# A change to a kernel

A Trainium2 kernel in raw Bass. Each change is traced through the code before it is run; then its result is given, and at the end why.

## The inputs

From the reference program:

~~~python
D_MODEL = 1024
BATCH = 1
SEQ = 512
DEPTH = 1
DEC_BATCH = 8
DEC_SEQ = 4
PAST_LEN = 2048
PAGE_SIZE = 128
H_A = 8
NOPE_DIM = 64
ROPE_DIM = 32
V_DIM = 64
Q_LORA = 768
KV_LORA = 256
MLA_THETA = 10000.0
H_B = 8
HD_B = 64
ROT_B = HD_B // 4
ROPE_THETA = 500000.0
DILATIONS = ((128, 1), (512, 4), (2048, 16))
WIN_MAX = 2048
BAND_BLOCK = 128
Q_BLOCK = 128
D_FF = -(-8 * D_MODEL // (3 * 256)) * 256
PLE_DIM = 256
EPS = 1e-6
NEG_INF = -1e30
B_WIDTH = H_B * HD_B
_A_END = Q_LORA + KV_LORA + ROPE_DIM
SPLIT_POINTS = (Q_LORA, Q_LORA + KV_LORA, _A_END, _A_END + B_WIDTH, _A_END + 2 * B_WIDTH)
IN_WIDTH = _A_END + 3 * B_WIDTH
MIX_WIDTH = H_A * V_DIM + H_B * HD_B
kernel_name = 'hybrid_mla_dilated_swa_decoder_step'
_drawn_inputs = setup_inputs
def setup_inputs(seed: int = 0) -> dict:
    key = jax.random.key(seed)
    keys = list(jax.random.split(key, 40))
    f32 = jnp.float32
    def nrm(shape, scale=1.0):
        return jax.random.normal(keys.pop(), shape, f32) * scale
    def gain(n):
        return 1.0 + 0.05 * jax.random.normal(keys.pop(), (DEPTH, n), f32)
    def dense(i, o):
        return nrm((DEPTH, i, o), i ** -0.5)
    n_pages = PAST_LEN // PAGE_SIZE
    n_used = DEC_BATCH * n_pages
    n_pool = n_used + max(1, n_used // 4)
    win_buf = min(WIN_MAX, PAST_LEN)
    page_table = jax.random.permutation(keys.pop(), n_pool)[:n_used].reshape(DEC_BATCH, n_pages).astype(jnp.int32)
    return {
        'x_prompt': nrm((BATCH, SEQ, D_MODEL)),
        'x_sample': nrm((DEC_BATCH, DEC_SEQ, D_MODEL)),
        'cache_latent': nrm((DEPTH, n_pool, PAGE_SIZE, KV_LORA)),
        'cache_krope': nrm((DEPTH, n_pool, PAGE_SIZE, ROPE_DIM)),
        'cache_swa_k': nrm((DEPTH, DEC_BATCH, win_buf, H_B, HD_B)),
        'cache_swa_v': nrm((DEPTH, DEC_BATCH, win_buf, H_B, HD_B)),
        'page_table': page_table,
        'p_prompt': nrm((DEPTH, BATCH, SEQ, PLE_DIM)),
        'p_sample': nrm((DEPTH, DEC_BATCH, DEC_SEQ, PLE_DIM)),
        'g_attn': gain(D_MODEL),
        'w_in': dense(D_MODEL, IN_WIDTH),
        'g_qa': gain(Q_LORA),
        'w_qb': dense(Q_LORA, H_A * (NOPE_DIM + ROPE_DIM)),
        'g_kva': gain(KV_LORA),
        'w_kvb': dense(KV_LORA, H_A * (NOPE_DIM + V_DIM)),
        'g_qn': gain(NOPE_DIM),
        'g_qr': gain(ROPE_DIM),
        'g_kn': gain(NOPE_DIM),
        'g_kr': gain(ROPE_DIM),
        'g_qs': gain(HD_B),
        'g_ks': gain(HD_B),
        'g_oa': gain(H_A * V_DIM),
        'g_ob': gain(B_WIDTH),
        'w_o': dense(MIX_WIDTH, D_MODEL),
        'g_ffn': gain(D_MODEL),
        'w_gate': dense(D_MODEL, D_FF),
        'w_up': dense(D_MODEL, D_FF),
        'w_down': dense(D_FF, D_MODEL),
        'g_ple': gain(D_MODEL),
        'w_ple_gate': dense(D_MODEL, D_MODEL),
        'b_ple_gate': nrm((DEPTH, D_MODEL), 0.02),
        'w_ple_proj': dense(PLE_DIM, D_MODEL),
    }
def setup_inputs(seed=0):
    import zlib
    import numpy as np
    out = dict(_drawn_inputs(seed))
    spreads = {}
    factors = {'g_qr': 5.034, 'g_kn': 2.971, 'g_ple': 8.0, 'b_ple_gate': 52.78}
    for name, (base, spread) in spreads.items():
        noise = np.random.default_rng([zlib.crc32(name.encode()), seed]).standard_normal(out[name].shape)
        drawn = base * np.exp(spread * noise) if base else spread * noise
        out[name] = __import__('jax').numpy.asarray(drawn.astype(out[name].dtype))
    for name, factor in factors.items():
        out[name] = (out[name] * factor).astype(out[name].dtype)
    return out
~~~

## The kernel

This version passes the check below. Parts that the changes do not touch are left out, as marked.

~~~python
from contextlib import ExitStack
import concourse.bass as bass
from concourse import mybir
F32 = mybir.dt.float32
F32R = mybir.dt.float32r
I32 = mybir.dt.int32
ACT = mybir.ActivationFunctionType
ALU = mybir.AluOpType
AX = mybir.AxisListType
MAX_ALL = bass.bass_isa.ReduceOp.max
P = 128
D = 1024
KD = D // P
NP_ = 512
NB, NQ = 8, 4
NS = NB * NQ
T = NP_ + NS
HT = T // 2
H = 8
NOPE, ROPE, HQ = 64, 32, 96
QL, KVL = 768, 256
KQ, KC = QL // P, KVL // P
# ... lines 23 to 25 left out
HP = H // 2
# ... lines 27 to 30 left out
NEG = -1e30
# ... lines 32 to 35 left out
U_LAT, U_KR, U_QS, U_KS, U_VS, U_SP = 6, 8, 9, 13, 17, 23
# ... lines 37 to 51 left out
C_MA = 5 * P
Z_64, Z_32, Z_CQ, Z_LAT = (C_Z + 32 * i for i in range(4))
C_MB = C_MA + 512
C_CS = C_MB + 512
C_SS = C_CS + T
C_CQ = C_SS + T
# ... lines 58 to 64 stand in the diff
C_X = C_M8 + 8
C_E1 = C_X + 2 * P
C_E2 = C_E1 + 16
NC_ = C_E2 + 16
G_ATT, G_FFN, G_PLE, B_PLE, G_QA, G_KVA, G_QN, G_KN, G_QS, G_KS, G_OA, G_OB, G_EPS, G_QR, G_KR, G_EPS2, G_EPS3, NG = (
    0, 8, 16, 24, 32, 38, 40, 41, 42, 43, 44, 48, 52, 53, 54, 55, 56, 57)
# ... lines 71 to 77 left out
def build(nc, x, cst, gains, win, wqb, wk, wv, wkt, wo, wgu, wdn, wdn2, wpl, plt, pgt, pgl, ck, cv, pt,
          y, o_lat, o_kr, o_ks, o_vs, o_ck, o_cv):
    with ExitStack() as ctx:
# ... lines 81 to 104 left out
        QN, QR = aT[:, 0:HP, :], uT[:, U_SP:U_SP + 2, :]
# ... lines 106 to 113 left out
        kv1 = at("kv1", [P, H * T], o_b)
# ... lines 115 to 117 left out
        KN = kv2[:, 0:2048].rearrange("p (t n) -> p t n", n=512)
# ... lines 119 to 128 left out
        C = sb("C", [P, NC_])
        G = sb("G", [P, NG])
        wK = sb("wK", [P, KC, 512])
        wV = sb("wV", [P, KC, 512])
        sq = sb("sq", [P, 2, T])
        R = sb("R", [P, 2, T])
# ... lines 135 to 151 left out
        xs = sb("xs", [P, T])
# ... lines 153 to 163 left out
        ps = [ctx.enter_context(nc.psum_tensor(f"ps{i}", [P, 2, 512], F32)) for i in range(4)]
# ... lines 165 to 175 left out
        n_rc, n_bc = sem("norm_reciprocal"), sem("norm_spread")
        n_sq, n_squ, n_rt, n_out, n_rot, n_nc, n_rope = (sem(n) for n in (
# ... lines 178 to 204 left out
        def cm(off, rows=slice(0, P), n=P):
            return C[rows, off:off + n]
        FULL, MID = slice(0, P), slice(NOPE, HQ)
        groups = []
        def group(tiles, gain, n=None, z=None, w=T, rope=None, split=None, acc=False, nr=2, wcol=None, late=False):
            groups.append(dict(src=tiles, dst=tiles, rows=FULL, n=n, gain=gain, z=z, w=w, rope=rope, split=split, acc=acc,
                               nr=nr, wcol=wcol, late=late))
            return len(groups) - 1
# ... lines 213 to 216 left out
        g_kr = group([uT[:, U_KR, :]], G_KR, z=Z_32, rope=rope_a, nr=4, wcol=C_X)
        g_lat = group([uT[:, U_LAT + k, :] for k in range(KC)], G_KVA, z=Z_LAT, wcol=C_W + 2 * P)
        g_qs = [group([uT[:, U_QS + i, :]], G_QS, z=Z_64, rope=rope_b, wcol=C_W + i * P) for i in range(HP)]
        g_ks = [group([uT[:, U_KS + i, :]], G_KS, z=Z_64, rope=rope_b, wcol=C_W + (HP + i) * P) for i in range(HP)]
        g_cq = group([None] * KQ, None, z=Z_CQ, nr=0)
        g_qr = [group([QR[:, i, :]], G_QR, z=Z_32, rope=rope_a, nr=4, wcol=C_X + i * P) for i in range(2)]
        g_qn = [group([QN[:, i, :]], G_QN, z=Z_64, wcol=C_W + (HP + i) * P) for i in range(HP)]
        g_oa = group([aT[:, k, :] for k in range(HP)], G_OA, H * HD, split=(oHi, oLo))
        g_ob = group([aT[:, HP + k, :] for k in range(HP)], G_OB, H * HD, split=(oHi[:, HP:KD, :], oLo[:, HP:KD, :]))
        g_f = group([hT[:, k, :] for k in range(KD)], G_FFN, D, split=a_split, acc=True, late=True)
        g_p = group([hT[:, k, :] for k in range(KD)], G_PLE, D, split=a_split, acc=True, late=True)
        g_kn = [group([KN[:, i, :]], G_KN, z=Z_64, w=NP_, wcol=C_W + i * P) for i in range(HP)]
        packs = [[g_x], [g_kr, g_lat], g_qs + g_ks, [g_cq] + g_qr + g_qn, g_kn, [g_oa], [g_ob], [g_f], [g_p]]
        P_X, P_IN, P_S, P_QH, P_KH, P_OA, P_OB, P_F, P_P = range(len(packs))
        pack_of = {g: (p, t) for p, gs in enumerate(packs) for t, g in enumerate(gs)}
        roots = [P_IN, P_KH, P_S, P_QH, P_OA, P_OB, P_F, P_P]
        rt_no = {p: i + 1 for i, p in enumerate(roots)}
        sums_free = {P_IN: 0, P_KH: 0, P_S: rt_no[P_IN], P_QH: rt_no[P_S], P_OA: rt_no[P_QH],
                     P_OB: rt_no[P_OA], P_F: rt_no[P_OB], P_P: rt_no[P_F]}
        scaled = [g_kr, g_lat] + g_kn + g_qs + g_ks + g_qr + g_qn + [g_oa, g_ob, g_f, g_p]
        out_no = {g: i + 1 for i, g in enumerate(scaled)}
        root_free = {P_QH: out_no[g_lat], P_OA: out_no[g_qn[-1]], P_OB: out_no[g_ks[-1]],
                     P_F: out_no[g_oa], P_P: out_no[g_ob]}
        spread_no = {g: i + 1 for i, g in enumerate(g for g in scaled if groups[g]["z"] is not None)}
        turning = [g_kr] + g_qs + g_ks + g_qr
        rope_no = {g: i + 1 for i, g in enumerate(turning)}
        tiles_before = [sum(len(g["src"]) for g in groups[1:i]) for i in range(len(groups) + 1)]
        sums_before = [sum(1 if g["acc"] else len(g["src"]) for g in groups[1:i]) for i in range(len(groups) + 1)]
        accs_before = [sum(len(g["src"]) for g in groups[:i] if g["acc"]) for i in range(len(groups) + 1)]
        splits_before = [sum(len(g["src"]) for g in groups[:i] if g["split"]) for i in range(len(groups) + 1)]
        def spread_pair(g):
            return ps[3 - g_qn.index(g) % 2] if g in g_qn else ps[2] if g == g_qr[1] else ps[3]
        def rot_pair(g):
            return ps[g_qr.index(g)] if g in g_qr else ps[3]
        def row_of(g):
            p, t = pack_of[g]
            return sum(groups[x]["nr"] for x in packs[p][:t])
# ... lines 254 to 261 stand in the diff
            if k >= 2:
                nc.scalar.wait_ge(n_squ, k - 1)
            nc.scalar.activation(sq[:, k % 2, 0:q["w"]], q["src"][j], ACT.Square).then_inc(n_sq, 1)
        def norm_squares(g):
            for j in range(len(groups[g]["src"])):
                norm_square(g, j)
        def acc_square(g, j, m=0):
# ... lines 269 to 272 left out
            src = hT[:, bass.ds(m + j, 1), :].rearrange("p t n -> p (t n)")
            nc.scalar.activation(sq[:, j % 2, :], src, ACT.Square).then_inc(n_sq, 1)
        def acc_clear(g):
            nc.vector.memset(R[:, 1 - pack_of[g][0] % 2, :], 0.0).then_inc(n_clr, 1)
        def dve_accumulate(g, j, m=0):
            acc = R[:, 1 - pack_of[g][0] % 2, :]
            nc.vector.wait_ge(n_clr, [x for x in range(len(groups)) if groups[x]["acc"]].index(g) + 1)
            nc.vector.wait_ge(n_acc, m + (accs_before[g] + j))
            nc.vector.wait_ge(n_sq, m + (tiles_before[g] + j + 1))
            nc.vector.tensor_tensor(acc, sq[:, j % 2, :], acc, ALU.add).then_inc(n_acc, 1)
        def raw_hi(g, j):
            gc = groups[g]["gain"] + j
            if g == g_x:
                nc.scalar.wait_ge(s_x[j // 2], 16)
            nc.scalar.activation(aHi[:, j, :], hT[:, j, :], ACT.Copy, scale=G[:, gc:gc + 1]).then_inc(n_hi, 1)
        def raw_lo(g, j):
            gc = groups[g]["gain"] + j
            nc.vector.wait_ge(n_hi, splits_before[g] + j + 1)
            nc.vector.scalar_tensor_tensor(out=aLo[:, j, :], in0=hT[:, j, :], scalar=G[:, gc:gc + 1], in1=aHi[:, j, :].bitcast(F32),
                                           op0=ALU.mult, op1=ALU.subtract).then_inc(n_lo, 1)
        def norm_root(p):
            g, w, rows = packs[p][-1], groups[packs[p][-1]]["w"], sum_rows(p)
            if p == P_KH:
                nc.scalar.wait_ge(kn_s, HP)
            else:
                nc.scalar.wait_ge(n_squ, sums_before[g + 1])
            if p in root_free:
# ... lines 300 to 308 stand in the diff
                k = splits_before[g] + j
                nc.scalar.wait_ge(n_tmp, k + 1 - KD)
                nc.scalar.activation(q["split"][0][:, j, :], tmp[:, k % 2, :], ACT.Copy).then_inc(n_hi, 1)
        def sqrt_table():
            nc.scalar.activation(warm[:, :], G[:, G_EPS:G_EPS + 1], ACT.Sqrt)
        def act_norm_split(p, between=None):
            if not groups[packs[p][0]]["acc"]:
                norm_squares(packs[p][0])
# ... lines 317 to 319 left out
            act_hi(packs[p][0])
        def dve_lo(g, j):
            q = groups[g]
# ... lines 323 to 332 left out
            nc.vector.wait_ge(w_hi, i + (u + 1))
            nc.vector.tensor_tensor(wLo[:, u % 2, 0:width], ring[:, u % 2, 0:width], wHi[:, u % 2, 0:width].bitcast(F32),
                                    ALU.subtract).then_inc(w_lo, 1)
        def sum_ones(g):
            q, p = groups[g], pack_of[g][0]
            out = sum_rows(p)
# ... lines 339 to 353 stand in the diff
        def pe_norm(g):
            q, p = groups[g], pack_of[g][0]
            if q["acc"]:
                hw, out = q["w"] // 2, sum_rows(p)
                nc.tensor.wait_ge(n_rt, sums_free[p])
                nc.tensor.wait_ge(n_acc, accs_before[g + 1])
                for a in range(2):
                    last = nc.tensor.matmul(ps[2][out, a, 0:hw], sum_ones(g), R[:, 1 - p % 2, a * hw:(a + 1) * hw],
                                            start=True, stop=True)
                last.then_inc(n_squ, 1)
                return
            for j in range(len(q["src"])):
# ... lines 366 to 376 stand in the diff
            nc.tensor.wait_ge(n_out, out_no[g])
            for a in range(2):
                last = nc.tensor.matmul(rot_pair(g)[:, a, 0:HT], C[:, q["rope"][0]:q["rope"][0] + P],
                                        q["dst"][0][:, a * HT:(a + 1) * HT], start=True, stop=True)
            last.then_inc(n_rot, 1)
        def pool_cos(g):
            q = groups[g]
            nc.gpsimd.wait_ge(n_out, out_no[g])
            if rope_no[g] > 1:
                nc.gpsimd.wait_ge(n_rope, rope_no[g] - 1)
            nc.gpsimd.tensor_tensor(tmp[:, 0, :], q["dst"][0], C[:, q["rope"][1]:q["rope"][1] + T],
                                    ALU.mult).then_inc(n_nc, 1)
        chain = dict(base=0, n=0)
        def link(ins):
            chain["n"] += 1
            ins.then_inc(dve, 1)
# ... lines 393 to 398 stand in the diff
            q, p = groups[g], pack_of[g][0]
            rows, w = q["rows"], q["w"]
            halves = lambda x: x.rearrange("p (a n) -> p a n", a=2)
            if q["z"] is None:
                nc.vector.wait_ge(n_rc, rt_no[p])
            else:
                nc.vector.wait_ge(n_bc, spread_no[g])
            for j, (src, dst) in enumerate(zip(q["src"], q["dst"])):
                gc = q["gain"] + (j if len(q["src"]) > 1 else 0)
                if q["split"]:
# ... lines 409 to 411 left out
                    nc.vector.scalar_tensor_tensor(out=tmp[:, k % 2, :], in0=src, scalar=G[rows, gc:gc + 1], in1=R[rows, p % 2, 0:w],
# ... lines 413 to 418 left out
                last = nc.vector.scalar_tensor_tensor(out=halves(dst), in0=halves(src), scalar=G[rows, gc:gc + 1], in1=spread_pair(g)[rows, :, 0:w // 2],
                                                      op0=ALU.mult, op1=ALU.mult)
            if q["split"]:
                dve_lo(g, len(q["src"]) - 1)
# ... lines 423 to 426 left out
        def dve_rope(g):
            q, i = groups[g], rope_no[g]
# ... lines 429 to 431 left out
            nc.vector.tensor_tensor(tmp[:, 1, :].rearrange("p (a n) -> p a n", a=2), rot_pair(g)[:, :, 0:HT],
                                    C[:, q["rope"][2]:q["rope"][2] + T].rearrange("p (a n) -> p a n", a=2),
# ... lines 434 to 437 left out
        def dve_norm_split(p, between=None):
            dve_recip(p)
            dve_scale(packs[p][0], between)
        def mm3(u, cols, pair, rows, x, i=0, k0=0, nk=KD, kw=P, step=0, parts=None, mid=None):
            if i is not None:
                nc.tensor.wait_ge(w_lo, i + (u + 1))
            hi, lo = wHi[:, u % 2, :], wLo[:, u % 2, :]
            for k in range(nk):
                if step:
                    nc.tensor.wait_ge(parts or n_lo, step + k)
                c = slice((k0 + k) * kw, (k0 + k) * kw + cols)
                for z, (w, xx) in enumerate(((hi, x[0]), (hi, x[1]), (lo, x[0]))):
                    for a in range(2):
                        ins = nc.tensor.matmul(pair[rows, a, 0:HT], w[:, c], xx[:, k, a * HT:(a + 1) * HT],
# ... lines 452 to 455 left out
        def sp_weight(u, src, i=0):
            if u >= 2:
                nc.sync.wait_ge(w_lo, i + (u - 1))
            nc.sync.dma_start(ring[:, u % 2, 0:src.shape[-1]], src).then_inc(w_in_[u % 2], 16)
        def sp_weight_loop(u0, n, src):
            pairs = src.rearrange("(f j) p n -> j f p n", j=2)
# ... lines 462 to 466 left out
        def own(h):
            return slice((h % 2) * HD, (h % 2) * HD + HD)
# ... lines 469 to 481 left out
        def _(sp):
            sp.dma_start(G[:, :], gains).then_inc(s_g, 16)
# ... lines 484 to 488 left out
            sp.dma_start(C[:, 0:C_MA], cst[:, 0:C_MA]).then_inc(s_c, 16)
            sp.dma_start(C[:, C_MA:], cst[:, C_MA:]).then_inc(s_c2, 16)
# ... lines 491 to 521 left out
            sp.wait_ge(a_pv, 2 * H)
# ... lines 523 to 526 left out
            sp.wait_ge(a_pv, 4 * H)
            load_win_k(0)
            sp.wait_ge(a_o, H)
# ... lines 530 to 559 left out
        def _(pool):
# ... lines 561 to 572 left out
            pool.tensor_tensor(xs[:, :], hT[:, 0, :], hT[:, 0, :], ALU.mult).then_inc(x_acc, 1)
            for k in range(1, KD):
# ... lines 575 to 580 left out
                pool.tensor_tensor(xs[:, :], xs[:, :], tmp[:, k % 2, :], ALU.add).then_inc(x_acc, 1)
# ... lines 582 to 589 left out
            pool.wait_ge(n_rope, rope_no[g_ks[-1]])
# ... lines 591 to 607 left out
        def _(act):
# ... lines 609 to 614 left out
            def key_copy(n):
# ... lines 616 to 620 left out
                act.activation(QR[:, n % 2, 0:NP_], KN[:, n, :], ACT.Square).then_inc(kn_q, 1)
            def vs_copy(t):
# ... lines 623 to 625 left out
                act.activation(vB[:, t, :] if t < 4 else vNew[0:NS, :], ps[3][0:n, t % 2, :], ACT.Copy,
                               scale=rT[0:n, t:t + 1]).then_inc(vs_ev, 1)
            def x_root():
                act.wait_ge(x_mm, 1)
                act.activation(rT[:, 0:4], ps[3][:, 0, 496:500], ACT.Sqrt, scale=1.0 / D, bias=G[:, G_EPS:G_EPS + 1])
                act.activation(rT[0:NS, 4:5], ps[3][0:NS, 0, 500:501], ACT.Sqrt, scale=1.0 / D,
                               bias=G[0:NS, G_EPS:G_EPS + 1]).then_inc(x_rt, 1)
# ... lines 633 to 656 left out
            for d in range(D_CQ, NIN):
# ... lines 658 to 661 left out
                act.activation(sq[:, k % 2, :].rearrange("p (a n) -> p a n", a=2), ps[d % 2][:, :, 0:HT], ACT.Square).then_inc(n_sq, 1)
                act.activation(cqHi[:, j, :].rearrange("p (a n) -> p a n", a=2), ps[d % 2][:, :, 0:HT], ACT.Copy,
                               scale=G[:, G_QA + j:G_QA + j + 1]).then_inc(cq_hi, 1)
# ... lines 665 to 667 left out
            for h in range(NQT):
                act.wait_ge(w_used, W_QB + h + 1)
                act.activation((QR[:, h, :] if h < 2 else QN[:, h - 2, :]).rearrange("p (a n) -> p a n", a=2),
                               ps[(NIN + h) % 2][:, :, 0:HT], ACT.Copy).then_inc(qb_ev, 1)
# ... lines 672 to 683 left out
            act.wait_ge(n_rope, rope_no[g_ks[-1]])
# ... lines 685 to 688 left out
            act.activation(rkN[:, :], rkN[:, :], ACT.Sqrt, scale=1.0 / NOPE, bias=G[0:NS, G_EPS:G_EPS + 1]).then_inc(k_rt, 1)
# ... lines 690 to 721 left out
            def key_root(b):
                act.wait_ge(k_ss, (b + 1) * NPG)
                act.activation(ssq[:, b % 2, :], ssq[:, b % 2, :], ACT.Sqrt, scale=1.0 / NOPE,
                               bias=G[:, G_EPS:G_EPS + 1]).then_inc(k_rt, 1)
# ... lines 726 to 728 left out
            def win_exps(b):
                act.activation(E[:, S_WIN:], S[:, S_WIN:], ACT.Exp, bias=nm[:, 1:2], accum_out=den[:, 1:2]).then_inc(m_e, 1)
            def scaled(b):
# ... lines 732 to 735 left out
                act.activation(On[:, KVL:], ps[3][:, 1, :], ACT.Copy, scale=rec[:, 1:2]).then_inc(m_on, 1)
# ... lines 737 to 751 left out
            act.activation(aT[:, 0:HP, NP_:T], ps[0][:, 0, 0:HP * NS].rearrange("p (c n) -> p c n", c=HP), ACT.Copy).then_inc(oa_ev, 1)
# ... lines 753 to 756 left out
            norm_root(P_OA)
# ... lines 758 to 760 left out
            norm_root(P_OB)
# ... lines 762 to 771 left out
            def act_ffn(w0, wd, tiles, width, before, after):
                def gate_up(f, j, nxt):
# ... lines 774 to 779 left out
                    act.activation(dst, sq[:, j, :], ACT.Copy).then_inc(h_hi, 1)
# ... lines 781 to 816 left out
            def act_ple(m, j, more):
                act.wait_ge(pl_rs, m + (j + 1))
                act.activation(tmp[:, j, :], tmp[:, j, :], ACT.Sigmoid, bias=G[:, bass.ds(m + (B_PLE + j), 1)]).then_inc(pl_act, 1)
                if more:
                    act_weight(W_PL + j + 2, PL_WIDE, m)
            with act.Fori(0, KD - 2, 2) as m:
                for j in range(2):
                    act_ple(m, j, True)
            for j in range(2):
                act_ple(KD - 2, j, False)
        @block.tensor
# ... lines 828 to 839 stand in the diff
                for t in range(5):
                    n = P if t < 4 else NS
                    last = mm(ps[3][0:n, 0, 496 + t:497 + t], xs[:, t * P:t * P + n], C[:, C_ONE:C_ONE + 1], start=True, stop=True)
                last.then_inc(x_mm, 1)
            def in_tile(d):
                if d >= 2:
# ... lines 846 to 848 left out
                mm3(W_IN + d, P, ps[d % 2], FULL, a_split, step=1 if d == 0 else 0, mid=pe_mid.get(d)).then_inc(w_used, 1)
            def query(h):
# ... lines 851 to 855 left out
                mm3(W_QB + h, P, ps[d % 2], FULL, (cqHi, cqLo), nk=KQ, step=0 if h else 1, parts=cq_lo,
# ... lines 857 to 867 left out
            def keys(n):
                if n < 2:
                    pe.wait_ge(vs_ev, n + 4)
                    pe.wait_ge(n_out, out_no[g_lat])
                    pe.wait_ge(s_wk, 32)
                else:
                    pe.wait_ge(k_ev, n - 1)
                for k in range(KC):
                    last = mm(ps[3][:, (n + 1) % 2, :], wK[:, k, n * P:(n + 1) * P], uT[:, U_LAT + k, 0:NP_],
                              start=(k == 0), stop=(k == KC - 1))
# ... lines 878 to 887 stand in the diff
                pe.wait_ge(k_ev, HP)
                pe.wait_ge(n_out, out_no[g_kn[n]] - 1)
                pe_spread(g_kn[n])
            heads_b = g_qs + g_ks
            def b_spread(i):
                if i == 0:
                    pe.wait_ge(n_out, out_no[g_kn[-1]])
                elif i == 1:
                    pe.wait_ge(n_out, out_no[heads_b[0]])
# ... lines 897 to 899 left out
            def b_rot(i):
                if i + 1 < len(heads_b):
                    pe.wait_ge(n_out, out_no[heads_b[i + 1]])
# ... lines 903 to 909 left out
            def lat_spread():
                pe.wait_ge(n_out, out_no[g_kr])
                pe_spread(g_lat)
            def kr_rot():
                pe.wait_ge(n_out, out_no[g_lat])
# ... lines 915 to 922 left out
            pe_post = {1: each((pe.wait_ge, s_c, 16), (pe_sum, g_kr)), 2: each((pe_sum, g_lat, 0)), 3: each((x_sum, P_IN), (pe_sum, g_lat, 1)), 4: x_mean, 5: kr_spread, 6: lat_spread,
# ... lines 924 to 927 left out
                       12: each((pe_sum, g_ks[0]), (key_sum, 2), (key_sum, 3)),
                       13: each((pe_sum, g_ks[1]), (key_spread, 0)), 14: each((pe_sum, g_ks[2]), (key_spread, 2)),
                       15: each((x_sum, P_S), (pe_sum, g_ks[3]))}
            pe_post.update({16: each((pe_sum, g_cq, 0))})
            pe_post.update({17 + i: each((pe_sum, g_cq, 1 + i), (b_spread, 1 + i)) for i in range(5)})
            pe_post.update({22: each((pe_sum, g_qr[0]), (b_spread, 6)), 23: each((pe_sum, g_qr[1]), (b_spread, 7)),
                            24: each((pe_sum, g_qn[0])), 25: each((pe_sum, g_qn[1]))})
# ... lines 935 to 938 left out
            def values_of(t):
                n = P if t < 4 else NS
                out = ps[1][:, t, :] if t < 2 else ps[0][:, t - 2, :] if t < 4 else ps[3][0:NS, 0, :]
                for k in range(KC):
                    last = mm(out, uT[:, U_LAT + k, t * P:t * P + n], (wV if t < 4 else wK)[:, k, :],
                              start=(k == 0), stop=(k == KC - 1))
                last.then_inc(v_mm, 1)
            pe_sum(g_qn[2])
# ... lines 947 to 949 left out
            x_sum(P_QH)
            pe_sum(g_qn[3])
# ... lines 952 to 954 left out
            pe.wait_ge(n_rr, rope_no[g_ks[-1]])
            values_of(4)
            for k in range(KC):
                last = pe.transpose(ps[3][0:NS, 1, k * P:(k + 1) * P], uT[:, U_LAT + k, NP_:T], cm(C_ID))
# ... lines 959 to 968 left out
            pe.wait_ge(n_out, out_no[g_qn[0]])
            pe_spread(g_qn[2])
            pe.wait_ge(n_out, out_no[g_qn[1]])
            pe_spread(g_qn[3])
            pe.wait_ge(n_rope, len(turning))
            pe.wait_ge(n_out, out_no[g_qn[3]])
# ... lines 975 to 1092 left out
            def row_max(b):
# ... lines 1094 to 1097 left out
                mm(ps[2][:, 1, 0:8], cm(C_DH), mX[:, :, :].rearrange("p a n -> p (a n)"), start=True, stop=True).then_inc(m_mx, 1)
            def values(b):
# ... lines 1100 to 1114 left out
                mm(ps[2][:, 1, 8:10], cm(C_DH), den[:, :], start=True, stop=True).then_inc(m_dn, 1)
            def turned(b):
                pe.wait_ge(m_on, b + 1)
                for c in range(HP):
                    mm(ps[2][:, 1, 64 + c * 8:72 + c * 8], On[:, KVL + c * P:KVL + (c + 1) * P],
                       C[:, C_DH + c * 8:C_DH + (c + 1) * 8], start=True, stop=True)
                for c in range(KC):
                    last = mm(ps[2][:, 1, 128 + c * 32:160 + c * 32], On[:, c * P:(c + 1) * P], C[:, C_DH:C_DH + 32],
# ... lines 1123 to 1125 left out
            pe.wait_ge(a_o, H)
# ... lines 1127 to 1138 left out
            for h in range(H):
                r = slice((h % 2) * HD, (h % 2) * HD + HD)
                for c in range(KC):
                    last = mm(ps[0][r, 0, (h // 2) * NS:(h // 2 + 1) * NS], wV[:, c, h * HD:(h + 1) * HD], oAbs[:, c, h, :],
# ... lines 1143 to 1146 left out
            for m in range(KD):
                if m >= 2:
                    pe.wait_ge(wo_ev, m - 1)
                mm3(W_O + m, P, ps[m % 2], FULL, o_split, step=0 if m else splits_before[g_oa] + 1).then_inc(w_used, 1)
            def pe_ffn(w0, wd, tiles, before):
                def gate_up(f, j, step=0):
                    pe.wait_ge(gu_ev[j], f + before // 2)
                    for z in range(2):
                        if before and j == 0:
                            pe.wait_ge(dn_ev[z], KD // 2)
                        mm3(w0 + 2 * j + z, P, ps[2 * j + z], FULL, a_split, i=f * 4, step=0 if z else step).then_inc(w_used, 1)
                        if step and not z:
                            pe_norm(g_f)
                if not before:
                    gate_up(0, 0, splits_before[g_f] + 1)
                    pe.wait_ge(n_rt, rt_no[P_F])
# ... lines 1163 to 1166 left out
                def down(m, j, **ready):
                    mm3(wd + j, P, ps[j], FULL, (hidHi, hidLo), i=m * 2, nk=tiles, **ready).then_inc(w_used, 1)
# ... lines 1169 to 1177 left out
            def ple(m, j, step=0):
                pe.wait_ge(pl_ev[j], m)
                mm3(W_PL + j, P, ps[2 * j], FULL, a_split, i=m * 2, step=step)
# ... lines 1181 to 1183 left out
                mm3(W_PL + j, P, ps[2 * j + 1], FULL, (plHi, plLo), i=None, k0=KD, nk=2).then_inc(w_used, 1)
            ple(0, 0, splits_before[g_p] + 1)
            pe.wait_ge(n_rt, rt_no[P_P])
            ple(0, 1)
            with pe.Fori(1, KD // 2) as m:
                for j in range(2):
                    ple(m, j)
        @block.vector
# ... lines 1192 to 1197 stand in the diff
                raw_lo(g_x, j)
                if j == 1:
                    dve_weight(0, W_WIDE)
            dve_weight(1, W_WIDE)
            def x_recip():
                v.wait_ge(x_rt, 1)
                v.reciprocal(rT[:, 0:4], rT[:, 0:4])
                v.reciprocal(rT[0:NS, 4:5], rT[0:NS, 4:5]).then_inc(x_rc, 1)
            def key_scale(n):
                dve_scale(g_kn[n])
            def cq_rest(j):
                v.wait_ge(cq_hi, j + 1)
                v.scalar_tensor_tensor(out=cqLo[:, j, :].rearrange("p (a n) -> p a n", a=2), in0=ps[(D_CQ + j) % 2][:, :, 0:HT],
                                       scalar=G[:, G_QA + j:G_QA + j + 1],
                                       in1=cqHi[:, j, :].rearrange("p (a n) -> p a n", a=2).bitcast(F32),
                                       op0=ALU.mult, op1=ALU.subtract).then_inc(cq_lo, 1)
            heads_b = g_qs + g_ks
# ... lines 1215 to 1217 left out
            dve_post = {3: lambda: dve_recip(P_IN), 4: x_recip, 5: lambda: dve_scale(g_kr), 6: lambda: dve_scale(g_lat),
                        12: lambda: dve_recip(P_KH), 13: lambda: key_scale(0), 14: lambda: key_scale(2), 15: lambda: dve_recip(P_S)}
# ... lines 1220 to 1231 left out
            dve_recip(P_QH)
# ... lines 1233 to 1235 left out
            v.tensor_reduce(rkN[:, :], tmp[0:NS, 1, 0:512].rearrange("p (h d) -> p h d", h=H), AX.X, ALU.add).then_inc(kn_ss, 1)
            v.wait_ge(k_rt, 1)
            link(v.reciprocal(rkN[:, :], rkN[:, :]))
            dve_rope(g_qr[0])
            dve_scale(g_qn[0])
            dve_rope(g_qr[1])
            for g in g_qn[1:]:
                dve_scale(g)
            for n in range(len(units) + LAG_PV + 1):
# ... lines 1245 to 1250 left out
                if n == NEW:
                    v.wait_ge(p_new, 1)
                    pair = score_pair(N_PLACE)
                    bhq = lambda x: x.rearrange("p (b h q) -> p b h q", b=NB, h=H)
                    link(v.tensor_tensor(bhq(tN[:, 0, :]), bhq(pair[0:NS, 1, 0:256]),
                                         rkN[:, :].unsqueeze(1).unsqueeze(3).broadcast_to([NS, NB, H, NQ]), ALU.mult))
                    link(v.tensor_tensor(tN[:, 0, :], pair[0:NS, 1, 256:512], tN[:, 0, :], ALU.add))
                    v.scalar_tensor_tensor(out=tN[:, 0, :], in0=tN[:, 0, :], scalar=SC_A, in1=C[0:NS, C_MN:C_MN + NB * 32],
                                           op0=ALU.mult, op1=ALU.add)
                    link(v.scalar_tensor_tensor(out=tN[:, 1, :], in0=pair[0:NS, 0, 0:256], scalar=SC_B,
                                                in1=C[0:NS, C_MX:C_MX + NB * 32], op0=ALU.mult, op1=ALU.add))
                    v.sem_inc(p_nr, 1)
                    link(v.transpose(sNew[:, :, :].rearrange("p a n -> p (a n)"), tN[:, :, :].rearrange("p a n -> p (a n)")))
                    v.tensor_reduce(mNew[0:NS, :, :], sNew[:, :, :].rearrange("p a (b n) -> p a b n", n=32), AX.X,
                                    ALU.max).then_inc(p_nw, 1)
                if n < len(units):
# ... lines 1267 to 1271 left out
                    for z in range(2):
                        v.wait_ge(a_s, 2 * n + z + 1)
                        v.tensor_tensor_reduce(probs_of(n, z)[:, 0:w], score_pair(place(n))[:, z, 0:w], C[:, mask:mask + w],
# ... lines 1275 to 1287 left out
                if n >= LAG_PV + 1:
                    p, i = units[n - LAG_PV - 1]
                    if i == 3:
                        v.wait_ge(a_pv, n - LAG_PV)
                        v.tensor_copy(aT[:, p, 0:NP_], ps[2][:, (n - LAG_PV - 1) // 4 % 2, :]).then_inc(a_o, 1)
# ... lines 1293 to 1301 left out
                if n == 10:
                    v.wait_ge(n_rope, len(turning))
                    v.tensor_scalar(qg[:, :, :], QN[:, :, NP_:T], G[:, G_KN:G_KN + 1], None, ALU.mult).then_inc(p_read, 1)
# ... lines 1305 to 1358 left out
            def recip(b):
                v.wait_ge(m_dn, b + 1)
                v.reciprocal(rec[:, :], ps[2][:, 1, 8:10]).then_inc(m_rc, 1)
# ... lines 1362 to 1402 left out
            def dve_ffn(w0, wd, tiles, width, before, after):
                def gate_up(f, j, nxt):
                    dve_weight(w0 + 2 * j + 2, nxt, f * 4)
                    rs = R[:, P_F % 2, :].rearrange("p (a n) -> p a n", a=2)
                    v.wait_ge(n_rc, rt_no[P_F])
# ... lines 1408 to 1411 left out
                    v.tensor_tensor(sq[:, j, :].rearrange("p (a n) -> p a n", a=2), ps[2 * j + 1][:, :, 0:HT], rs,
# ... lines 1413 to 1415 left out
                    v.tensor_tensor(sq[:, j, :], sq[:, j, :], tmp[:, j, :], ALU.mult).then_inc(h_tmp, 1)
# ... lines 1417 to 1419 left out
                    v.tensor_tensor(hidLo[:, one, :].rearrange("p a n -> p (a n)"), sq[:, j, :],
# ... lines 1421 to 1428 left out
                def down(m, j, u, wide, i, split=True):
                    v.wait_ge(w_used, m + (wd + j + 1))
                    h2 = hT[:, bass.ds(m + j, 1), :].rearrange("p t (a n) -> p (t a) n", a=2)
                    v.tensor_tensor(h2, ps[j][:, :, 0:HT], h2, ALU.add).then_inc(dn_ev[j], 1)
# ... lines 1433 to 1460 left out
            def ple(m, j, more):
                v.wait_ge(n_rc, rt_no[P_P])
                v.wait_ge(w_used, m + (W_PL + j + 1))
                v.tensor_tensor(tmp[:, j, :].rearrange("p (a n) -> p a n", a=2), ps[2 * j][:, :, 0:HT],
                                R[:, P_P % 2, :].rearrange("p (a n) -> p a n", a=2), ALU.mult).then_inc(pl_rs, 1)
                v.wait_ge(pl_act, m + (j + 1))
                t2 = tmp[:, j, :].rearrange("p (a n) -> p a n", a=2)
                o2 = sq[:, j, :].rearrange("p (a n) -> p a n", a=2)
                v.tensor_tensor(o2, ps[2 * j + 1][:, :, 0:HT], t2, ALU.mult).then_inc(pl_mul, 1)
# ... lines 1470 to 1479 left out
def constants():
    import numpy as np
    c = np.zeros((P, NC_), np.float32)
    i = np.arange(P)
    c[:, C_ONE:C_ONE + P] = 1
    c[:64, Z_64 + 15] = c[64:, Z_64 + 16] = 1 / HD
    for j in range(4):
        c[32 * j:32 * j + 32, Z_32 + 15 + j] = 1 / ROPE
    c[:, Z_CQ:Z_CQ + 32] = EPS / QL
# ... lines 1489 to 1497 stand in the diff
        inv = np.float32(theta) ** (-np.arange(half, dtype=np.float32) / np.float32(half))
        ang = pos[None] * inv[:, None]
        c[:, cs:cs + T] = 1
        for s0 in starts:
            for j in range(half):
# ... lines 1503 to 1509 left out
    def multiplicity(dist):
        n = sum((dist >= 0) & (dist <= w) & (dist % d == 0) for w, d in ((128, 1), (512, 4), (2048, 16)))
# ... lines 1512 to 1516 left out
    q = np.arange(NQ)
    older = 16 * np.arange(STR)[:, None] + np.arange(4)[None]
    key = np.concatenate([older.ravel(), np.arange(PAST - REC, PAST)]).reshape(NTW, 4, 32)
    for s in range(4):
        dist = PAST + q[:, None] - key[:, s].reshape(1, -1)
        c[32 * s:32 * s + 32, C_MW:C_MW + NTW * 32] = np.tile(multiplicity(dist), (H, 1))
    c[:, C_DH:C_DH + P] = i[:, None] % 32 == i[None] % 32
    c[:, C_M8:C_M8 + 8] = -1.0 * (i[:, None] // 32 == np.arange(8)[None] % 4)
    for b in range(NB):
        same = (np.arange(NS)[:, None] // NQ == b)
        dist = q[None] - np.arange(NS)[:, None] % NQ
        c[:NS, C_MN + b * 32:C_MN + (b + 1) * 32] = np.tile(np.where(same & (dist >= 0), 0, NEG), (1, H))
        c[:NS, C_MX + b * 32:C_MX + (b + 1) * 32] = np.tile(np.where(same, multiplicity(dist) * SC_B, NEG), (1, H))
    return c
def kernel(**inputs):
# ... lines 1532 to 1540 left out
    w_in, w_kvb = a["w_in"][0], a["w_kvb"][0].reshape(KVL, H, 2, NOPE)
    a_end = QL + KVL + ROPE
    in_cols = [np.tile(np.arange(a_end - ROPE, a_end), 4)]
    in_cols += [QL + P * m + np.arange(P) for m in range(2)] + [a_end + 1024 + P * m + np.arange(P) for m in range(HP)]
    in_cols += [a_end + P * m + np.arange(P) for m in range(2 * HP)] + [P * m + np.arange(P) for m in range(KQ)]
    head = HQ * np.arange(H)[:, None]
    q_rope, q_nope = head + NOPE + np.arange(ROPE)[None], head + np.arange(NOPE)[None]
# ... lines 1548 to 1555 left out
    for name, col in (("g_qn", G_QN), ("g_kn", G_KN), ("g_qr", G_QR), ("g_kr", G_KR)):
        gains[:, col] = np.tile(a[name][0], P // a[name].shape[-1])
    for name, col in (("g_qs", G_QS), ("g_ks", G_KS)):
# ... lines 1559 to 1562 left out
    old = np.arange(PAST - REC).reshape(STR, 16).T
    order = np.concatenate([old[4:].ravel(), old[:4].T.ravel(), np.arange(PAST - REC, PAST)])
    tok = lambda p, s: np.concatenate([p.reshape(NP_, -1), s.reshape(NS, -1)])
    arr = dict(
# ... lines 1567 to 1573 left out
        wkt=w_kvb[:, :, 0].reshape(KVL, HP, 2, NOPE).transpose(2, 3, 1, 0).reshape(P, HP, KVL),
# ... lines 1575 to 1597 left out
    def rows(x, width):
# ... lines 1599 to 1611 left out
~~~

## The check

Each version is built for the chip and then run in the instruction-level simulator with its race detector on. The run must end, and the outputs must be finite and agree with the reference within bounds. A version can fail by a data race, a semaphore race, a deadlock, NaN or inf, wrong values, a read of memory that it has not written, or a refusal by the build. The simulator fills memory that was never written with NaN and refuses most reads of bytes that still belong to an earlier tile. The race detector takes semaphore waits and drains, with what follows from them, as order. Queue order serves between TensorE's matmuls and transposes, except in the row-tile case below; on another engine it does not order a compute instruction's write after an earlier compute instruction's read, whatever the distance. It also counts as data races, when nothing orders them, two engines on one PSUM bank and 32-partition quadrant, reads included; two matmuls from different row tiles of one tiling mode into one bank and quadrant; and two Pool instructions in which different Q7 cores both read or both write the same 16 partitions, the cores being counted from each operand's start partition. A wait on an engine's compute instruction covers its earlier compute instructions. Most reads of SBUF or PSUM bytes last written under another tensor's name are refused, padding included.

## Change 1, to the kernel above

~~~diff
--- before.py
+++ after.py
@@ -58,7 +58,7 @@
 C_SQ = C_CQ + T
 C_MN = C_SQ + T
 C_MX = C_MN + NB * 32
-C_W, W_ROW = C_MN, 32
+C_W = C_MN
 C_MW = C_MN + H * P
 C_DH = C_MW + NTW * 32
 C_M8 = C_DH + P
@@ -254,8 +254,11 @@
         def sum_rows(p):
             if groups[packs[p][0]]["z"] is None:
                 return FULL
-            base = NOPE if p == P_KH else W_ROW
-            return slice(base, base + sum(groups[g]["nr"] for g in packs[p]))
+            base = NOPE if p == P_KH else 0
+            return slice(base, base + 32 + sum(groups[g]["nr"] for g in packs[p]))
+        def half_rows(p, a):
+            rows = sum_rows(p)
+            return slice(rows.start + 32, rows.stop) if a else slice(rows.start, rows.stop - 32)
         def norm_square(g, j=0):
             q = groups[g]
             k = sums_before[g] + j
@@ -300,9 +303,16 @@
                 nc.scalar.wait_ge(n_out, root_free[p])
             scale = 1.0 / groups[g]["n"] if groups[g]["n"] else 1.0
             eps = {P_IN: G_EPS2, P_S: G_EPS2, P_QH: G_EPS3}.get(p, G_EPS)
-            nc.scalar.activation(R[rows, p % 2, 0:w].rearrange("p (a n) -> p a n", a=2),
-                                 ps[2][rows, :, 0:w // 2], ACT.Sqrt, scale=scale,
-                                 bias=G[rows, eps:eps + 1]).then_inc(n_rt, 1)
+            if groups[g]["z"] is None:
+                nc.scalar.activation(R[rows, p % 2, 0:w].rearrange("p (a n) -> p a n", a=2),
+                                     ps[2][rows, :, 0:w // 2], ACT.Sqrt, scale=scale,
+                                     bias=G[rows, eps:eps + 1]).then_inc(n_rt, 1)
+                return
+            for a in range(2):
+                rows = half_rows(p, a)
+                last = nc.scalar.activation(R[rows, p % 2, 0:w // 2], ps[2][rows, 0, 0:w // 2], ACT.Sqrt, scale=scale,
+                                            bias=G[rows, eps:eps + 1])
+            last.then_inc(n_rt, 1)
         def act_hi(g):
             q = groups[g]
             for j in range(len(q["src"])):
@@ -339,15 +349,16 @@
             if q["z"] is None:
                 return C[:, C_ONE:C_ONE + P]
             start = q["z"] + (15 - row_of(g) if q["nr"] else 0)
-            return C[:, start:start + out.stop - out.start]
+            return C[:, start:start + out.stop - out.start - 32]
         def pe_sum(g, j=0):
             q, (p, t) = groups[g], pack_of[g]
-            hw, out, k = q["w"] // 2, sum_rows(p), tiles_before[g] + j
+            hw, k = q["w"] // 2, tiles_before[g] + j
             if t == 0 and j == 0 and sums_free[p]:
                 nc.tensor.wait_ge(n_rt, sums_free[p])
             nc.tensor.wait_ge(n_sq, k + 1)
             for a in range(2):
-                last = nc.tensor.matmul(ps[2][out, a, 0:hw], sum_ones(g), sq[:, k % 2, a * hw:(a + 1) * hw],
+                out = FULL if q["z"] is None else half_rows(p, a)
+                last = nc.tensor.matmul(ps[2][out, a if q["z"] is None else 0, 0:hw], sum_ones(g), sq[:, k % 2, a * hw:(a + 1) * hw],
                                         start=(j == 0 and t == 0), stop=(j == len(q["src"]) - 1 and g == packs[p][-1]),
                                         skip_group_check=True)
             last.then_inc(n_squ, 1)
@@ -366,11 +377,12 @@
                 pe_sum(g, j)
         def pe_spread(g):
             q, p = groups[g], pack_of[g][0]
-            hw, src = q["w"] // 2, sum_rows(p)
+            hw = q["w"] // 2
             nc.tensor.wait_ge(n_rc, rt_no[p])
             for a in range(2):
+                src = half_rows(p, a)
                 last = nc.tensor.matmul(spread_pair(g)[:, a, 0:hw], C[src, q["wcol"]:q["wcol"] + P],
-                                        R[src, p % 2, a * hw:(a + 1) * hw], start=True, stop=True)
+                                        R[src, p % 2, 0:hw], start=True, stop=True)
             last.then_inc(n_bc, 1)
         def pe_rot(g):
             q = groups[g]
@@ -393,6 +405,7 @@
             nc.vector.wait_ge(dve, chain["base"] + chain["n"])
         def dve_recip(p):
             rows, w = sum_rows(p), groups[packs[p][-1]]["w"]
+            w = w if groups[packs[p][-1]]["z"] is None else w // 2
             nc.vector.wait_ge(n_rt, rt_no[p])
             nc.vector.reciprocal(R[rows, p % 2, 0:w], R[rows, p % 2, 0:w]).then_inc(n_rc, 1)
         def dve_scale(g, between=None):
@@ -828,12 +841,12 @@
         def _(pe):
             mm = nc.tensor.matmul
             def x_sum(p):
-                out = sum_rows(p)
                 start = C_E2 if p == P_QH else C_E1
                 pe.wait_ge(s_c2, 16)
                 pe.wait_ge(x_acc, KD)
                 for a in range(2):
-                    mm(ps[2][out, a, 0:HT], C[:, start:start + out.stop - out.start], xs[:, a * HT:(a + 1) * HT],
+                    out = half_rows(p, a)
+                    mm(ps[2][out, 0, 0:HT], C[:, start:start + out.stop - out.start], xs[:, a * HT:(a + 1) * HT],
                        start=False, stop=False, skip_group_check=True)
             def x_mean():
                 pe.wait_ge(x_acc, KD)
@@ -878,10 +891,10 @@
                 last.then_inc(k_mm, 1)
             def key_sum(n):
                 g = g_kn[n]
-                out, hw = sum_rows(P_KH), NP_ // 2
+                hw = NP_ // 2
                 pe.wait_ge(kn_q, n + 1)
                 for a in range(2):
-                    last = mm(ps[2][out, a, 0:hw], sum_ones(g), QR[:, n % 2, a * hw:(a + 1) * hw], start=(n == 0),
+                    last = mm(ps[2][half_rows(P_KH, a), 0, 0:hw], sum_ones(g), QR[:, n % 2, a * hw:(a + 1) * hw], start=(n == 0),
                               stop=(n == HP - 1), skip_group_check=True)
                 last.then_inc(kn_s, 1)
             def key_spread(n):
@@ -1192,6 +1205,7 @@
         def _(v):
             for used in (h_tmp, pl_mul):
                 v.sem_inc(used, FIRST)
+            link(v.memset(R[:, :, :], 1.0))
             v.wait_ge(s_g, 16)
             for j in range(KD):
                 v.wait_ge(s_x[j // 2], 16)
@@ -1489,9 +1503,10 @@
     c[:, C_E1:C_E1 + 16] = EPS / D
     c[:, C_E2:C_E2 + 16] = EPS * EPS / D
     c[:, Z_LAT + 15:Z_LAT + 17] = 1 / KVL
-    c[W_ROW:W_ROW + 16, C_W:C_W + H * P] = np.arange(16)[:, None] == np.arange(H * P)[None] // 64
-    c[NOPE:NOPE + 8, C_W:C_W + HP * P] = np.arange(8)[:, None] == np.arange(HP * P)[None] // 64
-    c[W_ROW:W_ROW + 8, C_X:C_X + 2 * P] = np.arange(8)[:, None] == np.arange(2 * P)[None] // 32
+    for r in (0, 32):
+        c[r:r + 16, C_W:C_W + H * P] = np.arange(16)[:, None] == np.arange(H * P)[None] // 64
+        c[NOPE + r:NOPE + r + 8, C_W:C_W + HP * P] = np.arange(8)[:, None] == np.arange(HP * P)[None] // 64
+        c[r:r + 8, C_X:C_X + 2 * P] = np.arange(8)[:, None] == np.arange(2 * P)[None] // 32
     c[:, C_ID:C_ID + P] = np.eye(P)
     pos = np.concatenate([np.arange(NP_), np.tile(PAST + np.arange(NQ), NB)]).astype(np.float32)
     def rope(rot, cs, sn, starts, half, theta):
~~~

### Trace

1. The diff, in order.
   - `W_ROW` goes; `C_W = C_MN` stays.
   - `sum_rows`: base 0 (was 32) or 64 for `P_KH`, lengthened by 32. New `half_rows` picks the first or second block.
   - `norm_root`: two Sqrts for packs with `z`, both from bank 0 of `ps[2]` into `R[rows, p % 2, 0:w // 2]`; one `n_rt` increment.
   - `sum_ones` and `pe_sum`: width less 32, halves on two row blocks of bank 0.
   - `pe_spread`: half `a` reads `C` and `R` at `half_rows(p, a)`.
   - `dve_recip`: width `w // 2` over the longer row range.
   - `x_sum`, `key_sum`: same layout.
   - Vector block: `link(v.memset(R[:, :, :], 1.0))`.
   - `constants`: spread patterns at rows r and 64+r, for r in 0, 32.

2. Row numbers. `nr` totals: `P_IN` 4+2 = 6, `P_S` 8×2 = 16, `P_QH` 0+8+8 = 16, `P_KH` 8. `sum_rows` gives 0:38, 0:48, 0:48, 64:104. `half_rows` gives 0:6 and 32:38, then 0:16 and 32:48 twice, then 64:72 and 96:104. `sum_ones` width is 38-0-32 = 6, then 16, 16, 8, matching each output. The starts are 0/32/64/96, which the Trainium skill's TensorE page names as tile positions.

3. Do the two halves in one bank clear each other's written bits? With `start=True`, half 0 writes quadrant 0 and half 1 quadrant 1; `P_KH` uses quadrants 2 and 3. The Trainium skill's PSUM page gives the zero region as bank times the quadrants written. First trip `pe_sum(g_kr)` starts both quadrants; `x_sum(P_IN)` at step 3 adds with `start=False`; `pe_sum(g_lat, 1)` ends. `P_S` and `P_KH` interleave in disjoint quadrants. The Sqrt of `P_KH` reads quadrants 2 and 3 while PE may write 0 and 1, so there is no bank conflict.

4. Do the spreads collide across row tiles? Half 0 uses row tile 0 into bank 0 of the pair, half 1 row tile 32 into bank 1. The switch to tiles 64 and 96 for keys, and back, goes through `n_out` waits such as `pe.wait_ge(n_out, out_no[g_kn[-1]])`, or through `k_ev`. Nothing printed leaves two row tiles in one bank unordered.

5. Who writes the gap rows that `dve_recip` reads? Rows 6:32 of slot 1 at `P_IN`, rows 16:32 of slot 0 at `P_S`, and rows 72:96 of slot 0 at `P_KH` come from the memset of 1.0. Its `link` ends in `nc.vector.wait_ge(dve, chain["base"] + chain["n"])`, so later Vector work follows it. A reciprocal of 1.0 is 1.0. ACT's first write to `R` waits for `n_squ`, whose PE matmuls come after `mm3` waits on `w_lo`, incremented by Vector after the memset. For `P_QH`, rows 16:32 were last written by the `P_IN` reciprocal; `n_rc`, the spreads, `n_out` and `root_free[P_QH]` then order the `P_QH` root and its `n_rt`. Closed.

6. `n_rt`: the second Sqrt increments it, and a wait on an engine's compute instruction covers its earlier compute instructions. Counts stay one per pack. `dve_recip` covers columns 0:272 (256 for `P_KH`), exactly those the spread reads as `0:hw`.

7. Are the spread weights at rows 0:16 of `C` really what arrives? `C_W = C_MN`, and the pattern takes `H * P` = 1024 columns. In the same columns, `C_MN` is the new-token mask, `NB * 32` = 256 wide, and `C_MX = C_MN + 256` is another 256. `constants` fills these later:
   `c[:NS, C_MN + b * 32:C_MN + (b + 1) * 32] = ...`
   `c[:NS, C_MX + b * 32:C_MX + (b + 1) * 32] = ...`
   with NS = 32, so rows 0:32, columns `C_W` to `C_W + 511`. Formerly `W_ROW` = 32 put the pattern under rows 32:48, clear of the masks. Now the r = 0 pattern is written first and then overwritten: b = 0 takes columns 0:32 and 256:288; b = 3 takes 96:128 and 352:384; b = 7 takes 224:256 and 480:512. `C_W` columns 512:1024 survive.

8. Which spreads meet it? `g_qs[i]` at `C_W + i * P`, i = 0..3, cover columns 0:511, all hit at half 0. `g_ks` and `g_qn` use `(HP + i) * P`, from 512 on, and survive. `g_kn` reads rows 64:72 and 96:104, outside the masks. `C_X` lies elsewhere, so `g_kr` and `g_qr` survive. `g_lat` uses `C_W + 2 * P`, columns 256:384, i.e. `C_MX` for b = 0..3, hit at half 0.

9. Follow `g_lat`, the earliest. Half 0 has `src` = 0:6. For b = 2, columns 64:96, `same` is rows 8:12, so rows 0:6 all hold NEG = -1e30. The matmul gives about -1e30 times the sum of six positive reciprocals, instead of the latent's own reciprocal. `dve_scale(g_lat)` multiplies the latent by that, so tokens 0:272 come out near 1e30 in many partitions; finite so far, but meant for `o_lat` too.

10. Next, `keys(n)` multiplies `wK` by `uT[:, U_LAT + k, 0:NP_]`, giving keys near 1e30. ACT's `act.activation(QR[:, n % 2, 0:NP_], KN[:, n, :], ACT.Square)` squares them to about 1e60, above fp32's 3.4e38: inf. `key_sum` multiplies by `sum_ones`, which holds zeros, and inf times 0 is NaN; then Sqrt, reciprocal and the key scaling carry it into prompt attention. Half 1 (rows 32:38) remains sound, which does not help.

11. Does any later line restore rows 0:16? The final printed assignments in `constants` are the mask ones, followed by `return c`. The load `sp.dma_start(C[:, C_MA:], cst[:, C_MA:])` brings the image as it stands. No printed line rewrites the pattern's columns of `C` on chip.

12. Weighing: orders, counts, quadrants and gap rows all close. The overlap of spread weights with masks is certain on every schedule, and its first visible form is inf from the key squares, then NaN. Wrong finite latents come just before, but the run should be caught for non-finite values. Forecast: failure by NaN or inf.

Verdict before the run: it produces NaN or inf (chance of passing: 3 in 100).

### Result

The version produced NaN or inf.

~~~text
NonfiniteError: dt.float32@kv2_63_set:[[4096, 128], [1, 512]]_acted has 34816 nonfinite elements, 53.125%
~~~

## Trying a fix

Steps 7 to 9 found it: 34816 is 128 partitions times 272 tokens, half 0's share (53.125%) of the 512 key columns in `kv2`. Masked rows 0:16 of `C_W` must not be read; packs take rows 32 and 64, keys 0 and 96 from the surviving upper columns.

~~~diff
--- before.py
+++ after.py
@@ -226,5 +226,5 @@
         g_f = group([hT[:, k, :] for k in range(KD)], G_FFN, D, split=a_split, acc=True, late=True)
         g_p = group([hT[:, k, :] for k in range(KD)], G_PLE, D, split=a_split, acc=True, late=True)
-        g_kn = [group([KN[:, i, :]], G_KN, z=Z_64, w=NP_, wcol=C_W + i * P) for i in range(HP)]
+        g_kn = [group([KN[:, i, :]], G_KN, z=Z_64, w=NP_, wcol=C_W + (HP + i) * P) for i in range(HP)]
         packs = [[g_x], [g_kr, g_lat], g_qs + g_ks, [g_cq] + g_qr + g_qn, g_kn, [g_oa], [g_ob], [g_f], [g_p]]
         P_X, P_IN, P_S, P_QH, P_KH, P_OA, P_OB, P_F, P_P = range(len(packs))
@@ -252,12 +252,11 @@
             p, t = pack_of[g]
             return sum(groups[x]["nr"] for x in packs[p][:t])
-        def sum_rows(p):
+        def sum_rows(p, a=0):
             if groups[packs[p][0]]["z"] is None:
                 return FULL
-            base = NOPE if p == P_KH else 0
-            return slice(base, base + 32 + sum(groups[g]["nr"] for g in packs[p]))
+            base = ((0, 96) if p == P_KH else (32, 64))[a]
+            return slice(base, base + sum(groups[g]["nr"] for g in packs[p]))
         def half_rows(p, a):
-            rows = sum_rows(p)
-            return slice(rows.start + 32, rows.stop) if a else slice(rows.start, rows.stop - 32)
+            return sum_rows(p, a)
         def norm_square(g, j=0):
             q = groups[g]
@@ -350,5 +349,5 @@
                 return C[:, C_ONE:C_ONE + P]
             start = q["z"] + (15 - row_of(g) if q["nr"] else 0)
-            return C[:, start:start + out.stop - out.start - 32]
+            return C[:, start:start + out.stop - out.start]
         def pe_sum(g, j=0):
             q, (p, t) = groups[g], pack_of[g]
@@ -405,8 +404,11 @@
             nc.vector.wait_ge(dve, chain["base"] + chain["n"])
         def dve_recip(p):
-            rows, w = sum_rows(p), groups[packs[p][-1]]["w"]
-            w = w if groups[packs[p][-1]]["z"] is None else w // 2
+            parts = 1 if groups[packs[p][-1]]["z"] is None else 2
+            w = groups[packs[p][-1]]["w"] // parts
             nc.vector.wait_ge(n_rt, rt_no[p])
-            nc.vector.reciprocal(R[rows, p % 2, 0:w], R[rows, p % 2, 0:w]).then_inc(n_rc, 1)
+            for a in range(parts):
+                rows = sum_rows(p, a)
+                last = nc.vector.reciprocal(R[rows, p % 2, 0:w], R[rows, p % 2, 0:w])
+            last.then_inc(n_rc, 1)
         def dve_scale(g, between=None):
             q, p = groups[g], pack_of[g][0]
@@ -1504,7 +1506,8 @@
     c[:, C_E2:C_E2 + 16] = EPS * EPS / D
     c[:, Z_LAT + 15:Z_LAT + 17] = 1 / KVL
-    for r in (0, 32):
+    for r in (0, 96):
+        c[r:r + 8, C_W + HP * P:C_W + H * P] = np.arange(8)[:, None] == np.arange(HP * P)[None] // 64
+    for r in (32, 64):
         c[r:r + 16, C_W:C_W + H * P] = np.arange(16)[:, None] == np.arange(H * P)[None] // 64
-        c[NOPE + r:NOPE + r + 8, C_W:C_W + HP * P] = np.arange(8)[:, None] == np.arange(HP * P)[None] // 64
         c[r:r + 8, C_X:C_X + 2 * P] = np.arange(8)[:, None] == np.arange(2 * P)[None] // 32
     c[:, C_ID:C_ID + P] = np.eye(P)
~~~

No spread now reads a masked cell: rows 32 and 64 lie below the masks, and key row 0 reads only columns 512:1024 of the pattern. Sums and reciprocals of `P_S` and `P_KH` keep disjoint quadrants; reciprocals run per half with one increment, and `C` does not grow. The new risk is the altered row tiles of the key spreads sharing `ps[3]` with others, or a left-out reader of `sum_rows`. Both look modest, so a pass is expected. Chance of passing: 82 in 100.

The patched version passed the check.

The run confirms that moving the spread weights and their readers off the masked cells is enough in the simulator; the patched version was not run on a chip. The patch cures the fault and keeps both halves in bank 0. It gives up the one reciprocal over both row blocks, so the memset of `R` no longer feeds any printed reciprocal, yet stays. No run tested that, or any hunk, alone.

## Why change 1 failed

The deciding rule is in the code of `constants()`: where two assignments cover the same cells of `c`, the later one wins, and the mask lines come after the spread patterns. The earlier kernel was protected by `W_ROW` = 32, which put its patterns just past the mask rows 0:32. A chip gets the same constants and would compute corrupt latents and keys; not run there.

The trace in hindsight. The forecast was right, by the real cause. Step 7 decided it, by setting the weight rows 0:16 against `c[:NS, ...]` with NS = 32. Steps 8 to 10 carried it through `g_lat` to the Square of the keys. The count settles that half 1, with rows 32:38, stayed finite, as step 10 said, and that all partitions of the key tile were hit. The NaN from inf times 0 in `key_sum` was not reached, since the run stopped earlier. Step 4 rested partly on left-out lines around the key and head spreads. The patched version passed with other row tiles, so it does not settle that step for the tiles of change 1.

To carry over. When a change moves a constant block to other partitions, list every block that shares its columns, with its rows and its place in the order of assignment, before trusting the new rows.
